# A change to a kernel

A Trainium2 kernel in raw Bass. Each change is traced through the code before it is run; then its result is given, and at the end why.

## The inputs

From the reference program:

~~~python
D_MODEL = 2048
BATCH = 1
SEQ = 256
DEPTH = 1
POOL_WINDOWS = (2, 4, 8, 16)
POOL_GROUPS = 4
POOL_WIDTH = D_MODEL // 2
POOL_GROUP_DIM = POOL_WIDTH // POOL_GROUPS
GLA_HEADS = 4
GLA_KEY_DIM = D_MODEL // 2
GLA_VALUE_DIM = D_MODEL
GLA_HEAD_K = GLA_KEY_DIM // GLA_HEADS
GLA_HEAD_V = GLA_VALUE_DIM // GLA_HEADS
GLA_GATE_RANK = 16
GLA_GATE_TAU = 16.0
GLA_CHUNK = 64
D_FF = -(-8 * D_MODEL // (3 * 256)) * 256
N_BRANCHES = 2
EPS = 1e-6
IN_SIZES = (POOL_WIDTH, GLA_KEY_DIM, GLA_KEY_DIM, GLA_VALUE_DIM, GLA_GATE_RANK, GLA_VALUE_DIM, N_BRANCHES * D_MODEL)
D_IN = sum(IN_SIZES)
DEPTH_2 = 2
MEM_TOKENS = 256
ROPE_THETA = 10000.0
Q_BLOCK = 128
MLA_HEADS = D_MODEL // 256
QK_NOPE_DIM = 128
QK_ROPE_DIM = 64
QK_HEAD_DIM = QK_NOPE_DIM + QK_ROPE_DIM
V_HEAD_DIM = 128
Q_LORA_RANK = D_MODEL // 4
KV_LORA_RANK = D_MODEL // 8
MLA_WIDTH = MLA_HEADS * V_HEAD_DIM
CONV_WIDTH = D_MODEL // 4
CONV_K = 3
MEM_HEADS = 4
MEM_HEAD_DIM = D_MODEL // 16
def setup_inputs(seed=0):
    out = dict(first_inputs(seed))
    for name, value in second_inputs(seed + 1).items():
        if name != "x":
            out[name + "_2"] = value
    return out
def setup_inputs(seed=0):
    import zlib
    import numpy as np
    out = dict(_drawn_inputs(seed))
    spreads = {}
    factors = {'b_branch_gates': 8.0,
     'q_norm_g_2': 8.0,
     'kv_norm_g_2': 8.0,
     'mem_norm_g_2': 8.0,
     'post_norm_g_2': 3.627}
    for name, (base, spread) in spreads.items():
        noise = np.random.default_rng([zlib.crc32(name.encode()), seed]).standard_normal(out[name].shape)
        drawn = base * np.exp(spread * noise) if base else spread * noise
        out[name] = __import__('jax').numpy.asarray(drawn.astype(out[name].dtype))
    for name, factor in factors.items():
        out[name] = (out[name] * factor).astype(out[name].dtype)
    return out
~~~

## The kernel

This version passes the check below. Parts that the changes do not touch are left out, as marked.

~~~python
from contextlib import ExitStack
import numpy as np
import concourse.bass as bass
from concourse import mybir
F32 = mybir.dt.float32
F32R = mybir.dt.float32r
I32 = mybir.dt.int32
ACT = mybir.ActivationFunctionType
ALU = mybir.AluOpType
AX = mybir.AxisListType
T = 256
DM = 2048
KD = DM // 128
DFF = 5632
EPS = 1e-6
NRAW, NSPLIT, AHEAD = 6, 4, 3
# ... lines 17 to 52 left out
class Queues:
# ... lines 54 to 64 left out
    def put(self, engine, stage, fn, waits, by=1):
        sem = self.sem(stage)
        need = {}
        for w in waits:
            if w is not None:
# ... lines 70 to 74 left out
        self.count[stage] += by
        fn(self.engines[engine]).then_inc(sem, by)
        return stage, self.count[stage]
    def pe(self, fn, *waits, stage="pe_bg"):
        return self.put("tensor", stage, fn, waits)
    def dve(self, fn, *waits, stage="dve_bg"):
        return self.put("vector", stage, fn, waits)
    def act(self, fn, *waits, stage="act_bg"):
        return self.put("scalar", stage, fn, waits)
    def pool(self, fn, *waits, stage="pool"):
        return self.put("gpsimd", stage, fn, waits)
    def dma(self, stage, out, in_, *waits):
        return self.put("sync", stage, lambda e: e.dma_start(out, in_), waits, by=16)
class Halves:
    def __init__(self, h, l):
        self.h, self.l, self.ready, self.read = h, l, {}, None
# ... lines 91 to 95 left out
def turns(n):
    for _ in range(n):
        yield
def build(nc, a, cst, cpool, gains, out):
    with ExitStack() as ctx:
# ... lines 101 to 114 left out
        RA, RB, RC = 68, 100, 132
        def halves(name, nk, off_h, off_l):
            return Halves(at(name + "h", [128, nk, T], off_h, F32R), at(name + "l", [128, nk, T], off_l, F32R))
        pm = [ctx.enter_context(nc.psum_tensor(f"pm{i}", [128, 2, 512], F32)) for i in range(2)]
# ... lines 119 to 122 left out
        done = {}
        def acquire(*banks):
            for b in banks:
                if b not in busy:
                    busy.add(b)
# ... lines 128 to 133 left out
        def stat(n):
            cols[0] += n
            return st[:, cols[0] - n:cols[0]]
        gens = []
        def spawn(g):
            gens.append(g)
        def pump():
            for g in list(gens):
                try:
                    next(g)
                except StopIteration:
                    gens.remove(g)
        def until(cond):
            n = 0
            while not cond():
                assert gens and n < 20000, "nothing left to wait for"
                pump()
                n += 1
        def gcol(name, i):
            o = GAINS[name][0] + i
            return gain[:, o:o + 1]
        t_c = [q.dma("d_c0", ident[:, :], cst[:, C_ID:C_ID + 128])]
# ... lines 156 to 171 stand in the diff
            yield from turns(lead)
            def evacuate(p):
                b, i, n, t = p
# ... lines 175 to 182 stand in the diff
                    if pending:
                        evacuate(pending)
                        pending = None
                    yield
                def run(e, i=i, n=n, b=b):
                    for j in range(n):
                        for half in range(2):
                            o = j * T + half * 128
                            ins = e.transpose(pb[b][:, o:o + 128], src(i + j, half), ident[:, :])
                    return ins
                t = q.pe(run, t_c[0], *bank_free[b], *toks(i), *(toks(i + 1) if n == 2 else ()), stage="pe_t")
                if pending:
                    evacuate(pending)
                pending = (b, i, n, t)
                if after is not None:
# ... lines 198 to 200 left out
        def copy_transposed(src, toks, nft, dst, put, free=(), after=None):
            yield from turns(2)
            for i in range(0, nft, 2):
                n = min(2, nft - i)
                while (b := acquire(6, 7)) is None:
# ... lines 206 to 212 left out
                t = q.pe(run, t_c[0], *bank_free[b], *toks, stage="pe_t")
                yield
                view = pb[b][:, 0:n * T].rearrange("p (n t) -> p n t", t=T)
                c = q.act(lambda e, i=i, n=n, view=view: e.activation(dst(i, n), view, ACT.Copy), t, *free)
# ... lines 217 to 220 left out
        def rstd(parts, n, toks, into):
            width = parts[1]
            s = parts[0]
            if n > 1:
                r = stat(2)
                t = q.dve(lambda e: e.tensor_reduce(r, s.rearrange("p (h c) -> p h c", h=2), AX.X, ALU.add), *toks)
                s2, toks = r, (t,)
            else:
                s2 = s
            v = stat(2)
            t = q.dve(lambda e: e.tensor_scalar(v, s2, 1.0 / width, EPS, ALU.mult, ALU.add), *toks)
            return q.pool(lambda e: e.tensor_tensor(into, v, neg_half, ALU.pow), t, t_nh)
        junk_t = [None]
        def squares(src, ssout, *toks):
# ... lines 235 to 237 left out
            junk_t[0] = q.act(lambda e: e.activation(junk[:, 0:n], src, ACT.Square, accum_out=ssout),
                              *toks, junk_t[0])
# ... lines 240 to 243 left out
        def load(j):
            g, kts = slabs[j]
            r = raw[j % NRAW][:, 0:len(kts) * g.n].rearrange("p (k n) -> p k n", n=g.n)
            free = split_done[j - NRAW] if j >= NRAW else None
            o = 0
            for ap, w in g.cols:
                loads[j] = q.dma(f"d_w{j % NRAW}", r[:, :, o:o + w],
                                 ap[kts[0] * 128:(kts[-1] + 1) * 128, :].rearrange("(k p) n -> p k n", p=128), free)
                o += w
        def emit_split(j):
# ... lines 254 to 256 left out
            free = pe_done[j - NSPLIT] if j >= NSPLIT else None
            if g.gain is None:
                th = q.act(lambda e: e.activation(h[:, 0:n], r[:, 0:n], ACT.Copy), loads[j], free, stage="act_w")
                tl = q.dve(lambda e: e.tensor_tensor(l[:, 0:n], r[:, 0:n], h[:, 0:n].bitcast(F32), ALU.subtract),
                           th, stage="dve_w")
            else:
                for i, k in enumerate(kts):
                    s = slice(i * g.n, (i + 1) * g.n)
                    th = q.act(lambda e, s=s, k=k: e.activation(h[:, s], r[:, s], ACT.Copy, scale=gcol(g.gain, k)),
                               loads[j], free, t_gain, stage="act_w")
                for i, k in enumerate(kts):
                    s = slice(i * g.n, (i + 1) * g.n)
                    tl = q.dve(lambda e, s=s, k=k: e.scalar_tensor_tensor(
                        l[:, s], r[:, s], gcol(g.gain, k), h[:, s].bitcast(F32), ALU.mult, ALU.subtract),
                        th, t_gain, stage="dve_w")
            split_done.append(tl)
            if j + NRAW < len(slabs):
                load(j + NRAW)
        def stream(groups):
            for g in groups:
                for i in range(0, len(g.kts), g.per):
# ... lines 278 to 283 stand in the diff
            pump()
            n, pair = 0, 0
            for g in groups:
                until(lambda: pm_free[pair] is not None)
                acc, free = pm[pair], pm_free[pair]
                pm_free[pair] = None
                first, last = g.kts[0], g.kts[-1]
                for i in range(0, len(g.kts), g.per):
                    kts = g.kts[i:i + g.per]
                    while len(split_done) <= min(n + AHEAD, len(slabs) - 1):
                        emit_split(len(split_done))
                    h, l = wh[n % NSPLIT], wl[n % NSPLIT]
                    for m, k in enumerate(kts):
                        until(lambda: k in g.act.ready)
                        def run(e, k=k, m=m, h=h, l=l):
                            s = slice(m * g.n, (m + 1) * g.n)
                            for half in range(2):
                                t = slice(half * 128, half * 128 + 128)
                                o = acc[:, half, 0:g.n]
                                e.matmul(o, g.act.h[:, k, t], h[:, s], start=(k == first), stop=False)
                                e.matmul(o, g.act.h[:, k, t], l[:, s], start=False, stop=False)
                                ins = e.matmul(o, g.act.l[:, k, t], h[:, s], start=False, stop=(k == last))
                            return ins
                        tok = q.pe(run, split_done[n], g.act.ready[k], *free, stage="pe_w")
                        free = ()
                        pump()
                    pe_done.append(tok)
                    n += 1
                g.act.read = tok
                for act in g.renews:
                    act.ready.clear()
                def finish(g=g, acc=acc, tok=tok, pair=pair):
# ... lines 316 to 329 stand in the diff
        hT = halves("hT", 16, RA, RA + 16)
        rs1 = stat(2)
        ss1 = stat(8)
        def start():
            toks = []
            g = transposes(lambda ft, half: X0[:, half, ft * 128:(ft + 1) * 128], lambda ft: (t_x[ft // 4],), 16, hT, 0,
                           "mix_pre", lead=0, after=lambda t: done.update(x0T=t))
            for i, _ in enumerate(g):
                if i < 8:
                    half, c = i // 4, i % 4
                    toks.append(squares(X0[:, half, c * 512:(c + 1) * 512], ss1[:, half * 4 + c:half * 4 + c + 1], t_x[c]))
                yield
            done["x0sq"] = toks[-1]
            done["rs1"] = rstd((ss1, DM), 4, toks, rs1)
        spawn(start())
# ... lines 345 to 350 left out
        paT = halves("paT", 8, RC + 32, RC + 40)
        def fin_p(c):
            def fin(acc, tok, free_now):
# ... lines 354 to 356 left out
                for half in range(2):
                    t = q.act(lambda e, half=half: e.activation(
                        p_tm[:, half, c * 512:(c + 1) * 512], acc[:, half, :], ACT.Copy, scale=rs1[:, half:half + 1]),
                        tok, done["rs1"])
                free_now(t)
                yield from turns(2)
                for i in range(2):
                    ft0 = 4 * c + 2 * i
                    while (b := acquire(4, 5)) is None:
                        yield
                    def run(e, ft0=ft0, b=b):
                        for j in range(2):
                            for h in range(2):
                                ins = e.matmul(pb[b][:, j * T:(j + 1) * T], p_tm[:, h, (ft0 + j) * 128:(ft0 + j + 1) * 128],
                                               poolM[:, h, ft0 // 2, :], start=(h == 0), stop=(h == 1))
                        return ins
                    t1 = q.pe(run, t, done["pm"], *bank_free[b])
                    yield
                    t2 = q.dve(lambda e, ft0=ft0, b=b: e.tensor_copy(
                        dT[:, ft0:ft0 + 2, :], pb[b][:, :].rearrange("p (n t) -> p n t", t=T)), t1)
                    def run2(e, ft0=ft0, b=b):
                        for j in range(2):
                            for h in range(2):
                                ins = e.matmul(pb[b][:, j * T:(j + 1) * T], wpool[:, ft0 + h, j * 128:(j + 1) * 128],
                                               dT[:, ft0 + h, :], start=(h == 0), stop=(h == 1))
                        return ins
                    yield from turns(2)
                    t3 = q.pe(run2, t2, done["wp"])
# ... lines 385 to 391 stand in the diff
            return fin
        la = at("la", [128, 2, 1024], RB + 8)
        laH = at("laH", [128, 2, 1024], RB, F32R)
        laL = at("laL", [128, 2, 1024], RB + 8, F32R)
        latmp = at("latmp", [128, 4, 512], RB + 24)
        wgu = at("wgu", [17, 1024], 214.5)
        glr = at("glr", [128, 2, 16], 219.5)
        glrT = at("glrT", [32, T], 218.5)
        def constants():
            done["pm"] = q.dma("d_pm", poolM[:, :, :, :].rearrange("p a g t -> p (a g t)"), cpool)
            yield from turns(4)
            done["wp"] = q.dma("d_wp", wpool[:, :, :], a["w_pool"][0].rearrange("g (c p) d -> p (g c) d", p=128))
            yield from turns(4)
            q.dma("d_wgu", wgu[0:16, :], a["w_gate_up"][0])
            done["wgu"] = q.dma("d_wgu", wgu[16:17, :], a["b_gate"])
            yield
            q.dma("d_cm", cM0[:, :], cst[:, C_M:C_M + 1536])
            t = q.dma("d_cm", cMask[:, :], cst[:, C_MASK:C_MASK + 448])
            yield from turns(4)
# ... lines 411 to 413 left out
        def fin_g(acc, tok, free_now):
            while "rs1" not in done:
                yield
            for half in range(2):
                t = q.act(lambda e, half=half: e.activation(glr[:, half, :], acc[:, half, 0:16], ACT.Copy,
                                                            scale=rs1[:, half:half + 1]), tok, done["rs1"])
            free_now(t)
            yield from turns(2)
            while (b := acquire(6, 7)) is None:
# ... lines 423 to 427 left out
            t = q.pe(run, t, t_c[0], *bank_free[b], stage="pe_t")
# ... lines 429 to 431 left out
            yield from turns(2)
            tl = []
            for i in range(4):
                half, c = i // 2, i % 2
                while (b := acquire(4, 5)) is None:
# ... lines 437 to 444 left out
                t3 = q.dve(lambda e, lo=lo, tm=tm, b=b: e.scalar_tensor_tensor(tm, lo, -2.0, pb[b][:, :],
                                                                               ALU.mult, ALU.add), t2)
                release(b, t3)
                yield
                t4 = q.act(lambda e, tm=tm: e.activation(tm, tm, ACT.Exp, scale=-1.0), t3)
# ... lines 450 to 456 left out
            while 7 not in paT.ready:
                yield
            yield from turns(2)
            parts = []
            for i, (lo, tm, t2, t5) in enumerate(ends):
                parts.append((lo, i // 2, slice((i % 2) * 512, (i % 2) * 512 + 512), q.dve(
                    lambda e: e.tensor_tensor(lo, lo, tm, ALU.subtract), t2, t5)))
                yield
            yield from turns(2)
            th = []
            for lo, half, cs, t6 in parts:
                th.append(q.act(lambda e: e.activation(laH[:, half, cs], lo, ACT.Copy), t6, done["pool_pe"]))
                yield
            yield from turns(2)
            for (lo, half, cs, _), t7 in zip(parts, th):
                t8 = q.dve(lambda e: e.tensor_tensor(laL[:, half, cs], lo, laH[:, half, cs].bitcast(F32), ALU.subtract), t7)
# ... lines 473 to 478 left out
        class Heads:
            read = None
            ready = {}
# ... lines 482 to 489 left out
        oT.ready = {}
# ... lines 491 to 498 left out
        def take4():
            for i in range(4):
                if ring4_free[i] is not None:
# ... lines 502 to 505 left out
        def fin_qk(h):
            def fin(acc, tok, free_now):
                while done["head"] < h - 2 or (s := take4()) is None:
# ... lines 509 to 511 left out
                for half in range(2):
                    t = q.act(lambda e, half=half: e.activation(S[:, half, :], acc[:, half, :], ACT.Copy,
                                                                scale=rs1[:, half:half + 1]), tok, done["rs1"], *f)
# ... lines 515 to 517 left out
                def put(ft, c, tr):
                    hin[h, "q" if ft < 2 else "k"] = c
                    last.append(tr)
                yield from copy_transposed(lambda ft, half: S[:, half, ft * 128:(ft + 1) * 128], (t,), 4,
                                           lambda i, n: (HQ if i == 0 else HK)[h][:, :, :], put, free=w)
                ring4_free[s[0]] = (last[-1],)
            return fin
        def fin_v(h):
            def fin(acc, tok, free_now):
                for half in range(2):
                    t = q.act(lambda e, half=half: e.activation(HV[h][:, half, :], acc[:, half, :], ACT.Copy,
                                                                scale=rs1[:, half:half + 1]), tok, done["rs1"],
# ... lines 530 to 533 left out
                spawn(head(h))
            return fin
        rsil = {}
        def fin_r(h):
            def fin(acc, tok, free_now):
                while (s := take4()) is None:
                    yield
                i, f = s
                for half in range(2):
                    t = q.act(lambda e, half=half: e.activation(ring4[i][:, half, :], acc[:, half, :], ACT.Silu,
                                                                scale=rs1[:, half:half + 1]), tok, *f)
# ... lines 545 to 551 left out
        def head(h):
# ... lines 553 to 559 left out
            def decay_exp(b, ft, half, lo, t1):
                ts = slice(half * 128, half * 128 + 128)
# ... lines 562 to 580 left out
            for l, m in enumerate((*LEVELS, 128)):
                v = E[:, :, l, :].rearrange("p f (b s m) -> p f b s m", s=2, m=m)
                for s, src, key in ((0, K, "k"), (1, Q, "q")):
                    sv = src[:, :, :].rearrange("p f (b s m) -> p f b s m", s=2, m=m)
                    for f in range(2):
                        tx = q.dve(lambda e, v=v, sv=sv, s=s, f=f: e.tensor_tensor(
                            v[:, f, :, s, :], v[:, f, :, s, :], sv[:, f, :, s, :], ALU.mult), te, hin[h, key])
                if l % 2 == 1:
                    yield
            yield from turns(2)
            while (b2 := acquire(6, 7)) is None:
                yield
            def levels(e, half, b):
                ts = slice(half * 128, half * 128 + 128)
# ... lines 595 to 599 left out
            def blocks(e):
                for half in range(2):
                    ts = slice(half * 128, half * 128 + 128)
# ... lines 603 to 611 left out
            tc = q.dve(lambda e: e.tensor_scalar(AT[:, 2, :], pb[b2][:, 256:384], 1.0 / 16.0, None, ALU.mult), tb,
                       done["at_free"])
            ta = []
            for half in range(2):
                ta.append(q.dve(lambda e: e.scalar_tensor_tensor(
                    AT[:, half, :], pb[b2][:, half * 128:half * 128 + 128], 1.0 / 16.0, ident[:, :], ALU.mult, ALU.mult),
# ... lines 618 to 620 left out
            for half in range(2):
                tm.append(q.dve(lambda e: e.tensor_tensor(TMP[:, half, :], pb[4 + half][:, 0:448], cMask[:, :], ALU.mult),
                                tl[half], done["cM"], done.get("tmp")))
                fr[4 + half] = (tm[half],)
            for l, m in enumerate(LEVELS):
                for half in range(2):
                    v = AT[:, half, :].rearrange("p (b s m) -> p b s m", s=2, m=m)[:, :, 1, :]
                    ta[half] = q.dve(lambda e: e.tensor_tensor(
                        v, v, TMP[:, half, l * 64:l * 64 + 64].rearrange("p (b m) -> p b m", m=m), ALU.add),
# ... lines 630 to 633 left out
            yield from turns(2)
            osq = stat(2)
            ors = stat(2)
# ... lines 637 to 648 left out
            for half, tok in ((0, to0), (1, to)):
                po = pb[4 + half]
                ts2 = squares(po[:, :], osq[:, half:half + 1], tok)
                v1, r1 = stat(1), ors[:, half:half + 1]
                t = q.dve(lambda e: e.tensor_scalar(v1, osq[:, half:half + 1], 1.0 / 512, EPS, ALU.mult, ALU.add), ts2)
                t = q.pool(lambda e: e.tensor_tensor(r1, v1, neg_half[:, 0:1], ALU.pow), t)
                yield
                t = q.dve(lambda e: e.scalar_tensor_tensor(
                    R[:, half, :], po[:, :], r1, R[:, half, :], ALU.mult, ALU.mult), t, rt)
# ... lines 658 to 667 left out
            oT_h.ready = {}
            lastt = []
            yield from transposes(lambda ft, half: R[:, half, ft * 128:(ft + 1) * 128], lambda ft: on, 4, oT_h, 0,
                                  "gla", 0, free=(to,), after=lastt.append)
            ring4_free[ri] = (lastt[-1],)
            for k in range(4):
                oT.ready[h * 4 + k] = oT_h.ready[k]
# ... lines 675 to 681 left out
        def load_bias(n, *w):
            if n < 8:
                c, br = n // 2, n % 2
                bi_in[n] = q.dma(f"d_bi{n % 2}", BI[n % 2][:, :],
                                 b_br[br:br + 1, c * 512:(c + 1) * 512].broadcast_to([128, 512]), *w)
        def biases():
            yield from turns(60)
# ... lines 689 to 692 left out
        def fin_gate(c, br):
# ... lines 694 to 696 left out
            def fin(acc, tok, free_now):
                bt = bi_in[n]
                while (s := take4()) is None:
# ... lines 700 to 702 left out
                for half in range(2):
                    t = q.dve(lambda e, half=half: e.scalar_tensor_tensor(
                        G[:, half, :], acc[:, half, :], rs1[:, half:half + 1], BI[i][:, :], ALU.mult, ALU.add), tok, bt, *f)
                free_now(t)
                yield from turns(2)
# ... lines 708 to 712 left out
        def fin_branch(c, br):
            def fin(acc, tok, free_now):
# ... lines 715 to 718 left out
                t = q.dve(lambda e: e.tensor_tensor(G[:, :, :], acc[:, :, :], G[:, :, :], ALU.mult), tok, tg)
# ... lines 720 to 726 left out
                t = q.dve(lambda e: e.tensor_tensor(G0[:, :, :], G0[:, :, :], G[:, :, :], ALU.add), t, done["ga", c])
                ring4_free[r] = (t,)
                lastt = []
                yield
                yield from transposes(lambda ft, half: G0[:, half, ft * 128:(ft + 1) * 128], lambda ft: (t,), 4, mixT,
                                      4 * c, free=(done["gla_end"],), after=lastt.append, lead=3)
                ring4_free[r0] = (lastt[-1],)
                done["mix", c] = lastt[-1]
            return fin
        X = at("X", [128, 2, DM], RC)
        WO = at("WO", [128, 2, DM], RC + 16)
        BC = at("BC", [128, DM], RC + 32)
        MEM = at("MEM", [128, 2, DM], RC + 40)
        memT = halves("memT", 16, RA, RA + 16)
# ... lines 741 to 746 stand in the diff
                while not bct():
                    yield
# ... lines 749 to 754 stand in the diff
                free_now(t)
                done[tag, c] = (t, w[-1])
                yield
            return fin
# ... lines 759 to 772 stand in the diff
                o = out.rearrange("b (h p) d -> p (b h) d", p=128)
                for c in range(4):
                    add(c)
                    for half in range(2):
                        done["out"] = q.dma("d_out", o[:, half, c * 512:(c + 1) * 512],
# ... lines 778 to 789 stand in the diff
                                      sq_next[:, half * 4 + c:half * 4 + c + 1], txs[c, half]))
            done["rs", tag] = rstd((sq_next, DM), 4, sq, rs_next)
            done["xT", tag] = (lastt[-1], sq[-1])
        ssw, ss2, rs2 = stat(8), stat(8), stat(2)
        def bcast(name, dst, src, *w):
            done[name] = q.dma("d_bc", dst[:, :], src.broadcast_to([128, DM]), *w)
        def reload_x(w):
            for c in range(4):
                yield from turns(3)
                t = q.dma("d_x", X[:, :, c * 512:(c + 1) * 512], x_in[:, :, c * 512:(c + 1) * 512], *w)
            done["X"] = t
        def mem_prep():
            while ("mix", 3) not in done:
                yield
            yield from turns(8)
# ... lines 805 to 808 left out
            for c in range(4):
                yield from turns(3)
                tm.append(q.dma(f"d_m{c}", MEM[:, :, c * 512:(c + 1) * 512], m_in[:, :, c * 512:(c + 1) * 512], *w))
            spawn(reload_x(w))
            yield from turns(6)
            sq = []
            i = 0
            for _ in transposes(lambda ft, half: MEM[:, half, ft * 128:(ft + 1) * 128], lambda ft: (tm[ft // 4],), 16, memT, 0,
                                free=(hT.read,), lead=2):
# ... lines 818 to 822 left out
            done["rsm"] = rstd((ssm, DM), 4, sq, rsm)
        ssm, rsm = stat(8), stat(2)
        MST = [at(f"mst{i}", [128, 2, 512], 188 + 4 * i) for i in range(2)]
        def fin_mk(l):
            def fin(acc, tok, free_now):
# ... lines 828 to 830 left out
                for half in range(2):
                    t = q.act(lambda e, half=half: e.activation(S[:, half, :], acc[:, half, :], ACT.Copy,
                                                                scale=rsm[:, half:half + 1]), tok, done["rsm"])
                free_now(t)
                def put(ft, c, tr):
# ... lines 836 to 839 left out
        def fin_mv(l):
            def fin(acc, tok, free_now):
                while "rsm" not in done:
                    yield
                for half in range(2):
                    t = q.act(lambda e, half=half: e.activation(mv[l][:, half, :], acc[:, half, :], ACT.Copy,
                                                                scale=rsm[:, half:half + 1]), tok, done["rsm"])
# ... lines 847 to 850 left out
        facc = at("facc", [128, 2, DM], RC + 16)
# ... lines 852 to 854 left out
        BC2 = at("BC2", [128, DM], RA + 24)
        ssf, ss3, rs3 = stat(8), stat(8), stat(2)
        fhold = {}
        def take2(free_list):
            for i in range(len(free_list)):
                if free_list[i] is not None:
# ... lines 861 to 865 left out
        def fin_fgate(c):
            def fin(acc, tok, free_now):
                while (s := take2(fst_free)) is None or ("rs", "wo1") not in done:
                    yield
                i, f = s
                for half in range(2):
                    t = q.act(lambda e, half=half: e.activation(FST[i][:, half, :], acc[:, half, :], ACT.Silu,
                                                                scale=rs2[:, half:half + 1]), tok, done["rs", "wo1"], *f)
# ... lines 874 to 877 left out
        def fin_fup(c, part, kt0):
            def fin(acc, tok, free_now):
# ... lines 880 to 883 left out
                for half in range(2):
                    t = q.dve(lambda e, half=half: e.scalar_tensor_tensor(
                        S[:, half, :], acc[:, half, :], rs2[:, half:half + 1], S[:, half, :], ALU.mult, ALU.mult), tok, tg)
# ... lines 887 to 889 left out
                dst = fT[part % 2]
                if kt0 == 0:
                    dst.ready.clear()
                    dst.free = dst.read
                yield from transposes(lambda ft, half: S[:, half, ft * 128:(ft + 1) * 128], lambda ft: (t,), 4, dst, kt0,
                                      free=(dst.free, memT.read, done["xT", "wo1"][1]), after=lastt.append)
                fst_free[i] = (lastt[-1],)
            return fin
        def fin_down(part, c):
            def fin(acc, tok, free_now):
                cs = slice(c * 512, (c + 1) * 512)
                if part == 0:
                    t = q.act(lambda e: e.activation(facc[:, :, cs], acc[:, :, :], ACT.Copy), tok,
                              *done["xT", "wo1"])
                else:
                    t = q.dve(lambda e: e.tensor_tensor(facc[:, :, cs], acc[:, :, :], facc[:, :, cs], ALU.add),
                              tok, done["facc", c])
                free_now(t)
                done["facc", c] = t
                if part == 2 and c == 0:
                    bcast("bc2", BC2, a["norm_ffn_post"], memT.read, done["xT", "wo1"][1])
                if part == 3:
                    w = []
# ... lines 913 to 918 stand in the diff
                    done["ffn", c] = (t, w[-1])
                yield
            return fin
        xT3 = halves("xT3", 16, RB, RB + 16)
        yT = halves("yT", 16, RA, RA + 16)
        qlT = halves("qlT", 4, RA + 8, RA + 24)
        kvT = halves("kvT", 2, RA + 6, RA + 22)
        qT = at("qT", [128, 8, T], RC + 16)
        qTr = at("qTr", [128, 4, T], RC + 24)
        kT = at("kT", [128, 8, T], RC + 28)
        vt = at("vt", [128, 2, 8, 128], RC + 36)
        gates = [at(f"gt{i}", [128, 2, 512], RC + 44 + 4 * i) for i in range(4)]
# ... lines 931 to 940 left out
        WO2 = at("WO2", [128, 2, DM], RC + 16)
        BC3 = at("BC3", [128, DM], RC + 36)
        ang = [at(f"ang{i}", [128, 2, 32], 11.5 + 0.0) for i in range(1)]
        posi = at("posi", [128, 2], 222.625, I32)
        def rope_tables():
# ... lines 946 to 949 left out
            for h in range(2):
                tp = q.dma("d_pos", posi[:, h:h + 1], a["positions_2"][0:1, h * 128:(h + 1) * 128].rearrange("a p -> p a"), *w)
            tp = q.dma("d_pos", invf[:, :], cst[:, C_INV:C_INV + 32], *w)
            yield
            pf = stat(2)
# ... lines 955 to 957 left out
            for h in range(2):
                t = q.dve(lambda e, h=h: e.tensor_scalar(an[:, h, :], invf[:, :], pf[:, h:h + 1], None, ALU.mult), t0, *w)
# ... lines 960 to 964 left out
            step(lambda e: e.tensor_scalar(n, an, 1.0 / TWO_PI, big, ALU.mult, ALU.add))
            step(lambda e: e.tensor_scalar(n, n, -big, None, ALU.add))
            step(lambda e: e.tensor_scalar(nh, n, big2, None, ALU.add))
            step(lambda e: e.tensor_scalar(nh, nh, -big2, None, ALU.add))
            step(lambda e: e.tensor_tensor(nl, n, nh, ALU.subtract))
# ... lines 970 to 972 left out
            for bits in (8, 18, 29, 48):
                c = float(np.floor(rest * 2.0 ** bits + 0.5) / 2.0 ** bits) if bits < 48 else float(np.float32(rest))
                rest -= c
                for m in (nh, nl):
                    step(lambda e, c=c, m=m, s=(an if first else r): e.scalar_tensor_tensor(
                        r, m, -c, s, ALU.mult, ALU.add))
# ... lines 979 to 984 left out
            step(lambda e: e.tensor_scalar(r, r, TWO_PI / 4, None, ALU.add))
            step(lambda e: e.tensor_scalar(mk, r, pi, None, ALU.is_gt))
            step(lambda e: e.scalar_tensor_tensor(r, mk, -TWO_PI, r, ALU.mult, ALU.add))
# ... lines 988 to 993 left out
        def rope(src, dst, heads, toks, free):
            x1, x2 = src
            d1, d2 = dst
# ... lines 997 to 1000 left out
            w = (*toks, *done["rope"], done["rope_free"])
            q.dve(lambda e: e.tensor_tensor(v[0], x1, cb, ALU.mult), *w)
            t1 = q.dve(lambda e: e.tensor_tensor(v[1], x2, sb_, ALU.mult))
            q.dve(lambda e: e.tensor_tensor(v[2], x2, cb, ALU.mult))
            t2 = q.dve(lambda e: e.tensor_tensor(v[3], x1, sb_, ALU.mult))
            q.dve(lambda e: e.tensor_tensor(d1, v[0], v[1], ALU.subtract), t1, *free)
            t = q.dve(lambda e: e.tensor_tensor(d2, v[2], v[3], ALU.add), t2)
# ... lines 1008 to 1011 left out
        def layer(l):
            src_tag = "ffn" if l == 0 else "lay0"
# ... lines 1014 to 1020 left out
            ssq, rsq, sskv, rskv = stat(2), stat(2), stat(2), stat(2)
# ... lines 1022 to 1029 left out
            def fin_ql(acc, tok, free_now):
                while not need_rs() or (s := take_s2()) is None:
# ... lines 1032 to 1034 left out
                for half in range(2):
                    t = q.act(lambda e, half=half: e.activation(S[:, half, :], acc[:, half, :], ACT.Copy,
                                                                scale=rs[:, half:half + 1]), tok, rs_tok(), *f, *prior())
                free_now(t)
                w = [squares(S[:, half, :], ssq[:, half:half + 1], t) for half in range(2)]
                ent["rsq"] = rstd((ssq, 512), 1, w, rsq)
                yield
                lt = []
                yield from transposes(lambda ft, half: S[:, half, ft * 128:(ft + 1) * 128], lambda ft: (t,), 4, qlT, 0,
                                      f"q{l}", 0, free=prior(), after=lt.append)
                s2_free[i] = (lt[-1], w[-1])
            def fin_kv(acc, tok, free_now):
                while not need_rs() or "rope" not in done or (s := take_s2()) is None:
# ... lines 1048 to 1050 left out
                for half in range(2):
                    t = q.act(lambda e, half=half: e.activation(S[:, half, 0:320], acc[:, half, 0:320], ACT.Copy,
                                                                scale=rs[:, half:half + 1]), tok, rs_tok(), *f, *prior())
                free_now(t)
                w = [squares(S[:, half, 0:256], sskv[:, half:half + 1], t) for half in range(2)]
                ent["rskv"] = rstd((sskv, 256), 1, w, rskv)
                kp = S[:, :, 256:320].rearrange("p h (o d) -> p h o d", o=1)
                kd = kpd[:, :, 0:64].rearrange("p h (o d) -> p h o d", o=1)
                tr = rope((kp[:, :, :, 0:32], kp[:, :, :, 32:64]), (kd[:, :, :, 0:32], kd[:, :, :, 32:64]), 1, (t,),
                          (done.get("kpd_free"),))
                tr = q.dve(lambda e: e.tensor_copy(kpd[:, :, 64:128], kpd[:, :, 0:64]), tr)
                yield
                lt = []
                yield from transposes(lambda ft, half: S[:, half, ft * 128:(ft + 1) * 128], lambda ft: (t,), 2, kvT, 0,
                                      f"kv{l}", 0, free=prior(), after=lt.append)
                s2_free[i] = (lt[-1], w[-1], tr)
# ... lines 1067 to 1069 left out
                yield from copy_transposed(lambda ft, half: kpd[:, half, :], (tr,), 1,
                                           lambda i, n: kpeT[:, :].rearrange("p (o t) -> p o t", o=1), put,
                                           free=(done.get("att_end"),))
            def fin_qm(acc, tok, free_now):
                while not need_rs() or (s := take_s2()) is None:
# ... lines 1075 to 1077 left out
                for half in range(2):
                    t = q.act(lambda e, half=half: e.activation(S[:, half, :], acc[:, half, :], ACT.Copy,
                                                                scale=rs[:, half:half + 1]), tok, rs_tok(), *f, *prior())
# ... lines 1081 to 1085 left out
                yield from copy_transposed(lambda ft, half: S[:, half, ft * 128:(ft + 1) * 128], (t,), 4,
                                           lambda i, n: qmT[:, i:i + n, :], put, free=prior())
                s2_free[i] = (lt[-1],)
                spawn(mem_heads())
            def fin_gt(g):
                def fin(acc, tok, free_now):
                    while not need_rs():
                        yield
                    for half in range(2):
                        t = q.act(lambda e, half=half: e.activation(gates[g][:, half, :], acc[:, half, :], ACT.Silu,
                                                                    scale=rs[:, half:half + 1]), tok, rs_tok(), *prior(),
# ... lines 1097 to 1101 left out
            def attend(lane, scores, keys, v, scale, gate_ap, gate_key, kt, extra):
# ... lines 1103 to 1105 left out
                busy.add(bank)
# ... lines 1107 to 1119 left out
                t2 = q.dve(lambda e: e.tensor_scalar(nb, mx, -scale, None, ALU.mult), t2)
                yield
                for qh in range(2):
                    t3 = q.act(lambda e, qh=qh: e.activation(P[:, qh, :], pb[bank][:, qh * T:qh * T + T], ACT.Exp,
                                                             bias=nb[:, qh:qh + 1], scale=scale,
                                                             accum_out=ls[:, qh:qh + 1]), t2, par_p[lane], *extra)
                yield from turns(2)
                t4 = q.dve(lambda e: e.reciprocal(rl, ls), t3)
                while (b := acquire(6, 7)) is None:
# ... lines 1129 to 1135 left out
                t5 = q.pe(turn, t3, *bank_free[b], stage="pe_t")
# ... lines 1137 to 1140 left out
                yield from turns(2)
# ... lines 1142 to 1152 left out
                for qh in range(2):
                    t8 = q.dve(lambda e, qh=qh: e.scalar_tensor_tensor(
                        ys[:, qh, :], pb[bank][:, qh * 128:qh * 128 + 128], rl[:, qh:qh + 1], gate_ap[:, qh, :],
                        ALU.mult, ALU.mult), t7, t4, t5, ent[gate_key])
# ... lines 1157 to 1159 left out
                yield from transposes(lambda ft, half: ys[:, half, :], lambda ft: (t8,), 1, yT, kt,
                                      free=(kvT.read if kt in (6, 7) else None,), after=lt.append)
                par_p[lane] = lt[-1]
                return t7, t8
            def mem_heads():
                while ("mkT", l) not in done or ("mv", l) not in done:
                    yield
                def one(lane):
                    for h in (lane, lane + 2):
                        hs = slice(h * 128, h * 128 + 128)
                        e7, e8 = yield from attend(
                            lane, [(lambda qh, h=h: qmT[:, h, qh * 128:qh * 128 + 128], mkT[l][:, h, :])],
                            (ent["qm", h], done["mkT", l], done["mv", l]),
                            lambda kk, hs=hs: mv[l][:, kk, hs], 128.0 ** -0.5, gates[3][:, :, hs], ("gate", 3), 12 + h,
# ... lines 1174 to 1177 left out
                spawn(one(0))
                spawn(one(1))
                return
                yield
            def fin_uq(j):
                def fin(acc, tok, free_now):
                    while "rsq" not in ent or done["ropeo_free"] is None or (s := take_s2()) is None:
# ... lines 1185 to 1188 left out
                    for half in range(2):
                        t = q.act(lambda e, half=half: e.activation(S[:, half, :], acc[:, half, 0:384], ACT.Copy,
                                                                    scale=rsq[:, half:half + 1]), tok, ent["rsq"], *f)
# ... lines 1192 to 1194 left out
                    tr = rope((sv[:, :, :, 128:160], sv[:, :, :, 160:192]), (rv[:, :, :, 0:32], rv[:, :, :, 32:64]), 2,
# ... lines 1196 to 1201 left out
                    yield from copy_transposed(lambda ft, half: S[:, half, ft * 192:ft * 192 + 128], (t,), 2,
                                               lambda i, n: qT[:, 2 * j:2 * j + 2, :], put, free=prior())
# ... lines 1204 to 1206 left out
                    yield from copy_transposed(lambda ft, half: rope_o[:, half, :], (tr,), 1,
                                               lambda i, n: qTr[:, j:j + 1, :], put2, free=prior())
                    s2_free[i] = (lt[-1], tr)
                return fin
            def fin_ukv(j):
                def fin(acc, tok, free_now):
                    while "rskv" not in ent or (s := take_s2()) is None:
# ... lines 1214 to 1218 left out
                    for half in range(2):
                        av = acc[:, half, :].rearrange("p (h d) -> p h d", h=2)
                        t = q.act(lambda e, half=half, av=av: e.activation(
                            S[:, half, 0:256].rearrange("p (h d) -> p h d", h=2), av[:, :, 0:128], ACT.Copy,
                            scale=rskv[:, half:half + 1]), tok, ent["rskv"], *f)
                        t2 = q.act(lambda e, half=half, av=av: e.activation(
                            vt[:, half, 2 * j:2 * j + 2, :], av[:, :, 128:256], ACT.Copy,
                            scale=rskv[:, half:half + 1]), *prior())
# ... lines 1227 to 1233 left out
                    yield from copy_transposed(lambda ft, half: S[:, half, ft * 128:ft * 128 + 128], (t,), 2,
                                               lambda i, n: kT[:, 2 * j:2 * j + 2, :], put,
                                               free=(ent["mem_end", 0], ent["mem_end", 1], *prior()))
                    s2_free[i] = (lt[-1],)
                    ent["heads"] = 2 * j + 2
                    if j == 0:
                        spawn(heads(0))
                        spawn(heads(1))
                return fin
            def heads(lane):
                for h in range(lane, 8, 2):
                    while ent["heads"] <= h or "kpe" not in ent:
                        yield
                    hs = slice((h % 4) * 128, (h % 4) * 128 + 128)
                    r = slice(64 * (h % 2), 64 * (h % 2) + 64)
                    e7, e8 = yield from attend(
# ... lines 1250 to 1252 left out
                        lambda kk, h=h: vt[:, kk, h, :], 192.0 ** -0.5, gates[h // 4][:, :, hs], ("gate", h // 4), h, ())
# ... lines 1254 to 1259 left out
            def fin_gc(acc, tok, free_now):
# ... lines 1261 to 1263 left out
                for half in range(2):
                    t = q.act(lambda e, half=half: e.activation(S2[i][:, half, :], acc[:, half, :], ACT.Copy,
                                                                scale=rs[:, half:half + 1]), tok, rs_tok(), *f)
# ... lines 1267 to 1364 left out
        groups.append(G(hT, w_in, o_g, 16, fin_g, per=16))
# ... lines 1366 to 1470 left out
~~~

## The check

Each version is built for the chip and then run in the instruction-level simulator with its race detector on. The run must end, and the outputs must be finite and agree with the reference within bounds. A version can fail by a data race, a semaphore race, a deadlock, NaN or inf, wrong values, a read of memory that it has not written, or a refusal by the build. The simulator fills memory that was never written with NaN and refuses most reads of bytes that still belong to an earlier tile.

## Change 1, to the kernel above

~~~diff
--- before.py
+++ after.py
@@ -156,16 +156,21 @@
         def split(ps_view, dst, kt0, n, gname, gi, toks):
             if gname is None:
                 h = q.act(lambda e: e.activation(dst.h[:, kt0:kt0 + n, :], ps_view, ACT.Copy), *toks, stage="act_h")
-                return q.dve(lambda e: e.tensor_tensor(dst.l[:, kt0:kt0 + n, :], ps_view,
-                                                       dst.h[:, kt0:kt0 + n, :].bitcast(F32), ALU.subtract),
-                             h, stage="dve_l")
+                l = q.dve(lambda e: e.tensor_tensor(dst.l[:, kt0:kt0 + n, :], ps_view,
+                                                    dst.h[:, kt0:kt0 + n, :].bitcast(F32), ALU.subtract),
+                          h, stage="dve_l")
+                for j in range(n):
+                    dst.ready[kt0 + j] = l
+                return l
+            hs = []
             for j in range(n):
-                h = q.act(lambda e, j=j: e.activation(dst.h[:, kt0 + j, :], ps_view[:, j, :], ACT.Copy,
-                                                      scale=gcol(gname, gi + j)), *toks, t_gain, stage="act_h")
+                hs.append(q.act(lambda e, j=j: e.activation(dst.h[:, kt0 + j, :], ps_view[:, j, :], ACT.Copy,
+                                                      scale=gcol(gname, gi + j)), *toks, t_gain, stage="act_h"))
             for j in range(n):
                 l = q.dve(lambda e, j=j: e.scalar_tensor_tensor(
                     dst.l[:, kt0 + j, :], ps_view[:, j, :], gcol(gname, gi + j),
-                    dst.h[:, kt0 + j, :].bitcast(F32), ALU.mult, ALU.subtract), h, t_gain, stage="dve_l")
+                    dst.h[:, kt0 + j, :].bitcast(F32), ALU.mult, ALU.subtract), hs[-1], t_gain, stage="dve_l")
+                dst.ready[kt0 + j] = l
             return l
         def transposes(src, toks, nft, dst, kt0, gname=None, gi=0, free=(), after=None, lead=2):
             pending = None
@@ -175,8 +180,6 @@
                 view = pb[b][:, 0:n * T].rearrange("p (n t) -> p n t", t=T)
                 l = split(view, dst, kt0 + i, n, gname, gi + i, (t, *free))
                 release(b, l)
-                for j in range(n):
-                    dst.ready[kt0 + i + j] = l
             for i in range(0, nft, 2):
                 n = min(2, nft - i)
                 while (b := acquire(6, 7)) is None:
@@ -278,6 +281,8 @@
                     slabs.append((g, g.kts[i:i + g.per]))
             for j in range(NRAW):
                 load(j)
+                if j < 3:
+                    load_x(j + 1)
             for f in late_loads:
                 spawn(f())
             pump()
@@ -316,14 +321,19 @@
                     def free_now(*toks):
                         pm_free[pair] = toks
                     yield from g.fin(acc, tok, free_now)
-                spawn(finish())
+                f = finish()
+                if next(f, done) is not done:
+                    spawn(f)
                 pair = 1 - pair
             while gens:
                 pump()
         late_loads = []
         x_in = a["x"].rearrange("b (h p) d -> p (b h) d", p=128)
         X0 = at("x0", [128, 2, DM], RC)
-        t_x = [q.dma(f"d_xc{c}", X0[:, :, c * 512:(c + 1) * 512], x_in[:, :, c * 512:(c + 1) * 512]) for c in range(4)]
+        t_x = []
+        def load_x(c):
+            t_x.append(q.dma(f"d_xc{c}", X0[:, :, c * 512:(c + 1) * 512], x_in[:, :, c * 512:(c + 1) * 512]))
+        load_x(0)
         t_gain = q.dma("d_g", gain[:, :], gains)
         neg_half = stat(2)
         t_nh = q.pool(lambda e: e.memset(neg_half, -0.5))
@@ -385,7 +395,6 @@
                     yield
                     l = split(pb[b][:, :].rearrange("p (n t) -> p n t", t=T), paT, ft0, 2, "pool", ft0, (t3,))
                     release(b, l)
-                    paT.ready[ft0] = paT.ready[ft0 + 1] = l
                     done["pool_pe"] = t3
                     done["pool_dve"] = l
                     yield
@@ -741,6 +750,9 @@
         mkT = [at(f"mkT{l}", [128, 4, T], 200 + 8 * l) for l in range(2)]
         mv = [at(f"mv{l}", [128, 2, 512], 204 + 8 * l) for l in range(2)]
         x2T = halves("x2T", 16, RB, RB + 16)
+        def root(ssq, tok):
+            r = stat(2)
+            return r, rstd((ssq, DM), 4, [tok], r)
         def fin_out(c, WOt, BCt, bct, ssq, tag, prior=()):
             def fin(acc, tok, free_now):
                 w = []
@@ -749,6 +761,8 @@
                 for half in range(2):
                     w.append(squares(acc[:, half, :], ssq[:, half * 4 + c:half * 4 + c + 1], tok))
                 cs = slice(c * 512, (c + 1) * 512)
+                if c == 3:
+                    done["r", tag] = root(ssq, w[-1])
                 for half in range(2):
                     t = q.dve(lambda e, half=half: e.tensor_tensor(WOt[:, half, cs], acc[:, half, :], BCt[:, cs], ALU.mult),
                               *w, bct(), *[p() for p in prior])
@@ -759,14 +773,16 @@
         def residual(tag, WOt, Xt, ssq, xt, dstT, gname, sq_next, rs_next, free, out_dma=False):
             while any((tag, c) not in done for c in range(4)) or (tag == "wo1" and "X" not in done):
                 yield
-            r = stat(2)
-            tr = rstd((ssq, DM), 4, [done[tag, 3][1]], r)
+            r, tr = done["r", tag]
             txs = {}
             sq = []
-            def add(c):
-                cs = slice(c * 512, (c + 1) * 512)
-                for half in range(2):
-                    txs[c, half] = q.dve(lambda e, half=half: e.scalar_tensor_tensor(
+            def add(c, pieces=1):
+                for i in range(pieces):
+                    w = 512 // pieces
+                    add_piece(c, slice(c * 512 + i * w, c * 512 + (i + 1) * w), i)
+            def add_piece(c, cs, i):
+                for half in range(2):
+                    txs[c, half, i] = txs[c, half] = q.dve(lambda e, half=half: e.scalar_tensor_tensor(
                         Xt[:, half, cs], WOt[:, half, cs], r[:, half:half + 1], Xt[:, half, cs], ALU.mult, ALU.add),
                         tr, done[tag, c][0], xt())
             if out_dma:
@@ -778,12 +794,13 @@
                                             Xt[:, half, c * 512:(c + 1) * 512], txs[c, half])
                 return
             lastt = []
-            add(0)
+            yield from turns(4 if tag == "wo1" else 0)
+            add(0, 2)
             for c in range(4):
                 if c < 3:
                     add(c + 1)
                 yield from transposes(lambda ft, half: Xt[:, half, (4 * c + ft) * 128:(4 * c + ft + 1) * 128],
-                                      lambda ft: (txs[c, 0], txs[c, 1]), 4, dstT, 4 * c, gname, 4 * c, free=free(),
+                                      lambda ft: (txs[c, 0, 0], txs[c, 1, 0]) if ft < 2 and c == 0 else (txs[c, 0], txs[c, 1]), 4, dstT, 4 * c, gname, 4 * c, free=free(),
                                       after=lastt.append, lead=0)
                 for half in range(2):
                     sq.append(squares(Xt[:, half, c * 512:(c + 1) * 512],
@@ -913,6 +930,8 @@
                     yield
                     for half in range(2):
                         w.append(squares(facc[:, half, cs], ssf[:, half * 4 + c:half * 4 + c + 1], t))
+                    if c == 3:
+                        done["r", "ffn"] = root(ssf, w[-1])
                     for half in range(2):
                         t = q.dve(lambda e, half=half: e.tensor_tensor(facc[:, half, cs], facc[:, half, cs], BC2[:, cs],
                                                                        ALU.mult), *w, done["bc2"])
~~~

### Trace

1. The hunks in order.
- `split`: now sets `dst.ready` itself; in the gain case each k-tile gets its own `l` token; stages `act_h`, `dve_l`.
- `evacuate`: the `ready` loop is removed.
- `stream`: `load_x(j + 1)` follows `load(j)` for j < 3; semaphores `d_xc1..3`.
- `finish`: its first step runs at once; `pm_free`, `done`.
- `t_x`: starts with one entry and grows in `stream`.
- `fin_p`: the `paT.ready` line is removed.
- `root`: new; `stat(2)` plus `rstd`.
- `fin_out`: calls `root` at c == 3.
- `residual`: reads `done["r", tag]`; `add` takes pieces; `turns(4)` for "wo1"; narrower transpose tokens.
- `fin_down`: calls `root` at part 3, c == 3.

2. `split` without gain: `ready[kt0 + j] = l` with the caller's `kt0 + i`, the same keys and token as the removed loop. In `fin_p`, `split(..., ft0, 2, ...)` sets keys ft0 and ft0 + 1, matching the removed line.

3. `split` with gain, n = 2. Is `ready[k]` now too early? The matmul on k reads `h[:, k]` and `l[:, k]`. The token is the instruction that writes `l[:, k]`, and it waits on `hs[-1]`, the higher `act_h` count, which covers both Copy activations. `release(b, l)` still carries the last `l`, so the bank is freed after both reads. Both VectorE reads of the bank start after ScalarE's last read, so two engines never meet on it. The second `l` is not read by the matmul on the first k.

4. `t_x` at build time. Can `t_x[c]` be indexed before it exists? `spawn(start())` only appends the generator. In `stream` the loop over j = 0..5 appends entries 1, 2, 3 at j = 0, 1, 2, before `pump()`. `start` then reads `t_x[0..3]`. Each chunk keeps its own semaphore and is waited at 16. `load(j)` for j < 6 has `free = None`, so no wait stands ahead of the x loads on the sync queue. A pump before `stream` in omitted lines would raise an index error; none is printed.

5. Early step of `finish`. A bare `yield` returns None, which is not `done`, so the generator is spawned; one that ends at once is dropped. The first segment now runs before generators already in `gens` take their next turn, and later segments come one pump earlier against older generators. Which `done` lookups lose their cover?
- `fin_p`, `fin_g`, `fin_mv`, `fin_fgate`, `fin_ql`: guarded by `while` loops (that of `fin_p`, lines 354 to 356, is omitted). `fin_qk` and `fin_v` run many pumps after `done["rs1"]`.
- `fin_down` part ≥ 1: `done["facc", c]` is set in the first segment of the previous part, now earlier still.
- `fin_down` part 0: `*done["xT", "wo1"]` is unguarded. The preceding gate and up groups consume all 16 k-tiles of `x2T`, and the down group needs `fT` from `fin_fup`, whose `free` already looks up the same key. It exists by then.
- `fin_branch`: `done["ga", c]` comes from the previous branch group, at least one group of pumps earlier; lines 715 to 726 are partly omitted.

6. `g.act.read = tok` and the `renews` clear precede `finish`, so the first segment sees them. Can `ready.clear()` now wipe a token set earlier? `ready` was set in `evacuate` directly after `split`, in the same generator step, so the moment within a step is unchanged. `fin_fup` with `kt0 == 0` clears `dst.ready` one pump earlier, which narrows the time a stale entry is visible. Ring slots pass their free tokens through `take4` and `take2`, whatever the order of takers.

7. `root` in `fin_out`. At c = 3 the reduce reads `ssq[:, 0:8]` and waits on `w[-1]` only. Are columns for c = 0..2 written? `squares` chains each call on `junk_t[0]`, so the last waits on all earlier ones, provided they were emitted earlier. Order of emission: if `bct()` is true, each finish emits its squares immediately at its group's end, c = 0, 1, 2, 3. If `bct()` is false, c = 0 and c = 1 hold both `pm` pairs, so group 2 stalls in `until(pm_free[pair] is not None)`. They resume in list order within one pump, before group 2 begins. Hence c = 3 is last. The token equals the old `done[tag, 3][1]`.

8. VectorE neighbours in `fin_out`: reduce, then `tensor_scalar` waiting on it, then the two `WOt` multiplies. The GpSimd `pow` waits on `t` and `t_nh`; its operands are SBUF `stat` columns. The multiplies do not wait on GpSimd, so no cycle arises. The number of `stat` columns is unchanged, since one `root` per tag replaces the call in `residual`. `done["r", tag]` is set before `done[tag, 3]`, which `residual` requires.

9. `root` in `fin_down`. Part 3: the add, `free_now`, one `yield`, then squares. Each c emits its squares on the next pump, inside the following group's first k, so c = 0..2 precede c = 3. `done["r", "ffn"]` is set before `done["ffn", 3]`, and the tag matches `src_tag = "ffn"`. The multiply overwrites `facc` after `*w`, as before.

10. `add(0, 2)`: w = 256. Piece 0 covers columns 0:256, halves 0 and 1; piece 1 covers 256:512. `txs[0, half]` ends as piece 1. Each instruction still waits on `tr`, `done[tag, 0][0]` and `xt()`. `add(1)` has w = 512 and slice 512:1024; `add(3)` gives 1536:2048. The `out_dma` path uses `pieces=1` and keeps its tokens. Keys of length 2 and 3 do not clash.

11. Transposes for c = 0. Pair i = 0 reads ft 0 and 1, columns 0:256 of both halves, waiting on `txs[0, 0, 0]` and `txs[0, 1, 0]`, the writers of exactly those bytes. Pair i = 2 reads 256:512 and waits on piece 1. Piece 1 may write while pair 0 reads, but the columns are disjoint SBUF bytes. The conditional lies wholly in the lambda body, and `c` is current while `yield from` runs.

12. `squares` for c = 0 reads columns 0:512 of one half and waits on `txs[0, half]`, piece 1 only. Is piece 0 covered? Both increment `dve_bg`: piece 0 gives counts N+1 and N+2, piece 1 N+3 and N+4. The Trainium skill, "PSUM — Partial Sum Buffer", states that the VectorE queue is strict FIFO and that an increment attached to an instruction fires on its completion. A count of N+3 therefore includes piece 0. Later readers of `Xt` follow through the same count.

13. `turns(4)` for "wo1" delays emission and removes no wait. `until(k in g.act.ready)` keeps pumping while `residual` stays in `gens`. Every token waited on was emitted earlier, so the queues cannot form a cycle.

14. Weighing. No printed line shows an unordered access, an unwritten read or an illegal operand. The riskiest new access is the earlier reduce over `ssq`, closed by the `junk_t[0]` chain and the emission order of steps 7 and 9; next is the transpose on columns 0:256, closed by `(txs[c, 0, 0], txs[c, 1, 0])`. The remaining risk lies in omitted first segments that now run one pump earlier. The version is expected to pass.

Verdict before the run: it passes the check (chance of passing: 80 in 100).

### Result

The version passed the check.

## Why change 1 passed

A near version failed with a data race:

~~~text
PsumBankConflict: PSUM bank conflict (core 0): DVE READ(pb6) and the earlier Activation READ(pb6) both use PSUM bank 6, partitions 0-31, and nothing orders them: the earlier instruction is Activation instruction #3 and engine DVE is only synchronized with Activation instructions through #2.
Prior Instruction I-210 : ACT Activation out=[dt.float32r@hTh_75_set+256:[[4096, 128], [1, 256]]] in=[dt.float32@pb6_set+256:[[512, 128], [1, 256]], 0, dt.float32@gain_50_set+1:[[144, 128], [1, 1]], 0] func=ActivationFunctionType.Copy  update:S[act_h]++1
[cut]
~~~

From that version to this one:

~~~diff
--- before.py
+++ after.py
@@ -170,5 +170,5 @@
                 l = q.dve(lambda e, j=j: e.scalar_tensor_tensor(
                     dst.l[:, kt0 + j, :], ps_view[:, j, :], gcol(gname, gi + j),
-                    dst.h[:, kt0 + j, :].bitcast(F32), ALU.mult, ALU.subtract), hs[j], t_gain, stage="dve_l")
+                    dst.h[:, kt0 + j, :].bitcast(F32), ALU.mult, ALU.subtract), hs[-1], t_gain, stage="dve_l")
                 dst.ready[kt0 + j] = l
             return l
~~~

The place most easily broken is the gain branch of `split`, where ScalarE and VectorE both read one PSUM bank. With n = 2, `ps_view` spans columns 0:512 of `pb[b]`. The activation for j = 0 reads 0:256 and the one for j = 1 reads 256:512.

The near version waited on `hs[j]`. That covers the data, since `l[:, kt0]` needs only `h[:, kt0]`, but it frees the first VectorE read while the second activation may still be reading the bank. The message fits: I-210 reads `pb6_set+256` and writes `hTh_75_set+256`, so it is the j = 1 activation. It is Activation #3, and the DVE is synchronized only through #2. The DVE instruction is not printed and is likely the j = 0 `scalar_tensor_tensor`.

The deciding rule is in the Trainium skill, "PSUM — Partial Sum Buffer": two engines on one bank and quadrant collide, read against read and on disjoint columns too. The message agrees with it.

`hs[-1]` keeps it right: both VectorE reads wait for the last activation. In the original kernel the variable `h` held that same last token after its loop. Only the `ready` tokens became per k-tile, and they guard SBUF reads. A run on the chip: not run.

The trace in hindsight. One sentence of step 4 overstates: a single pump before `stream` would index only `t_x[0]` (ft 0 and 1, and c = 0 in `squares`), which exists; the index error would come at the next pump, at `t_x[1]`. Step 3 decided it: `hs[-1]` puts both VectorE reads after ScalarE's last read of the bank, the line whose loss the near version shows. Steps 5 and 6 rested on left-out lines in `fin_p`, `fin_branch`, `take4` and `take2`; step 4 on no pump occurring before `stream`; step 7 on the left-out part of `squares`. The result settles, for the simulator, that the earlier first segments find their `done` keys, that `t_x` is full when indexed, and that the earlier reduce over `ssq` and the 0:256 transposes are ordered.

To carry over. When waits are narrowed from one token per group to one per slice, check whether the slices lie in one PSUM bank: a VectorE read must be ordered with every ScalarE read of that bank and quadrant, before or after it, not just with the instruction that produced its own data.
